# A change to a kernel

A Trainium2 kernel in Tile. Each change is traced through the code before it is run; then its result is given, and at the end why.

## The inputs

From the reference program:

~~~python
D_MODEL = 1024
BATCH = 1
SEQ = 512
DEPTH = 2
PLE_DIM = 256
HEAD_DIM = 64
N_Q_HEADS = 16
N_KV_HEADS = 4
Q_PER_KV = N_Q_HEADS // N_KV_HEADS
WINDOW = 128
BLOCK = 128
ROPE_THETA = 10000.0
ATT_Q = N_Q_HEADS * HEAD_DIM
ATT_KV = N_KV_HEADS * HEAD_DIM
RW_HEADS = 16
RW_HEAD = 64
RW_DIM = RW_HEADS * RW_HEAD
DECAY_RANK = 64
ICLR_RANK = 64
GATE_RANK = 160
RW_SHIFT_COLS = 3 * RW_DIM + DECAY_RANK + ICLR_RANK + GATE_RANK
D_IN = ATT_Q + 2 * ATT_KV + RW_SHIFT_COLS + 2 * D_MODEL
FFN_DIM = 2816
CONV_W = 3
NORM_EPS = 1e-6
GN_EPS = 64e-5
kernel_name = 'hybrid_swa_sink_rwkv7_convffn_ple'
_drawn_inputs = setup_inputs
def setup_inputs(seed: int = 0) -> dict:
    key = jax.random.key(seed)
    ks = iter(jax.random.split(key, 40))
    def nrm(shape, scale):
        return jax.random.normal(next(ks), shape, jnp.float32) * scale
    def gain(n):
        return 1.0 + nrm((DEPTH, n), 0.05)
    L = DEPTH
    return {
        'x': nrm((BATCH, SEQ, D_MODEL), 1.0),
        'p': nrm((DEPTH, BATCH, SEQ, PLE_DIM), 1.0),
        'positions': jnp.broadcast_to(jnp.arange(SEQ, dtype=jnp.int32)[None], (BATCH, SEQ)),
        'norm_mix_pre': gain(D_MODEL),
        'w_in': nrm((L, D_MODEL, D_IN), D_MODEL ** -0.5),
        'att_sinks': nrm((L, N_Q_HEADS), 0.5),
        'w_o_att': nrm((L, ATT_Q, D_MODEL), ATT_Q ** -0.5),
        'rw_mu': jax.random.uniform(next(ks), (L, RW_SHIFT_COLS), jnp.float32),
        'rw_w0': nrm((L, RW_DIM), 0.5),
        'rw_w2': nrm((L, DECAY_RANK, RW_DIM), DECAY_RANK ** -0.5),
        'rw_a0': nrm((L, RW_DIM), 0.5),
        'rw_a2': nrm((L, ICLR_RANK, RW_DIM), ICLR_RANK ** -0.5),
        'rw_g2': nrm((L, GATE_RANK, RW_DIM), GATE_RANK ** -0.5),
        'rw_k_k': 0.85 + nrm((L, RW_DIM), 0.1),
        'rw_k_a': 1.0 + nrm((L, RW_DIM), 0.1),
        'rw_r_k': nrm((L, RW_HEADS, RW_HEAD), 0.1),
        'rw_gn_w': gain(RW_DIM),
        'rw_gn_b': nrm((L, RW_DIM), 0.01),
        'w_o_rw': nrm((L, RW_DIM, D_MODEL), RW_DIM ** -0.5),
        'w_out': nrm((L, D_MODEL, D_MODEL), D_MODEL ** -0.5),
        'norm_mix_post': gain(D_MODEL),
        'norm_ffn_pre': gain(D_MODEL),
        'w_up': nrm((L, D_MODEL, 2 * FFN_DIM), D_MODEL ** -0.5),
        'conv_w': nrm((L, CONV_W, 2 * FFN_DIM), CONV_W ** -0.5),
        'conv_b': nrm((L, 2 * FFN_DIM), 0.01),
        'w_down': nrm((L, FFN_DIM, D_MODEL), FFN_DIM ** -0.5),
        'norm_ffn_post': gain(D_MODEL),
        'w_ple': nrm((L, PLE_DIM, D_MODEL), PLE_DIM ** -0.5),
        'w_ple_gate': nrm((L, D_MODEL, D_MODEL), D_MODEL ** -0.5),
        'norm_ple': gain(D_MODEL),
    }
def setup_inputs(seed=0):
    import zlib
    import numpy as np
    out = dict(_drawn_inputs(seed))
    spreads = {}
    factors = {'att_sinks': 4.558, 'rw_gn_b': 5.219, 'conv_b': 4.903}
    for name, (base, spread) in spreads.items():
        noise = np.random.default_rng([zlib.crc32(name.encode()), seed]).standard_normal(out[name].shape)
        drawn = base * np.exp(spread * noise) if base else spread * noise
        out[name] = __import__('jax').numpy.asarray(drawn.astype(out[name].dtype))
    for name, factor in factors.items():
        out[name] = (out[name] * factor).astype(out[name].dtype)
    return out
~~~

## The kernel

This version passes the check below. Parts that the changes do not touch are left out, as marked.

~~~python
from contextlib import ExitStack
import numpy as np
import concourse.bass as bass
import concourse.tile as tile
from concourse import mybir
from concourse._compat import with_exitstack
from concourse.masks import make_identity
F32 = mybir.dt.float32
F32R = mybir.dt.float32r
I32 = mybir.dt.int32
AF = mybir.ActivationFunctionType
ALU = mybir.AluOpType
AX = mybir.AxisListType
PSUM = bass.MemoryType.PSUM
DRAM = bass.MemoryType.DRAM
P = 128
T = 512
DM = 1024
KT = DM // P
C = 64
NC = T // C
NB = T // P
TH = T // 2
PRIO = 3000
HALVES = (slice(0, TH), slice(TH, T))
FF = 2816
FT = FF // P
NORM_EPS = 1e-6
GN_EPS = 64e-5
DECAY = float(np.exp(-0.5))
NEG = -1e30
RSQRT_SEED = 1597463007.0
V_NAMES = [
# ... lines 34 to 38 left out
V_OFF = {}
# ... lines 40 to 43 left out
NV = _o
class Ctx:
    pass
class Trunk:
    def __init__(self, ctx, tc, a, out, L, dbg):
# ... lines 49 to 51 left out
        self.cls = "x"
        self.pre = {}
        self.lo_eng = nc.vector
        self.const = ctx.enter_context(tc.tile_pool(name="const", bufs=1))
        self.wpool = ctx.enter_context(tc.tile_pool(name="wpool", bufs=1))
        self.small = ctx.enter_context(tc.tile_pool(name="small", bufs=4))
        self.sp = ctx.enter_context(tc.tile_pool(name="spool", bufs=1))
        self.psm = ctx.enter_context(tc.tile_pool(name="psm", bufs=1, space=PSUM))
        self.pst = ctx.enter_context(tc.tile_pool(name="pst", bufs=2, space=PSUM))
        self.pss = ctx.enter_context(tc.tile_pool(name="pss", bufs=3, space=PSUM))
        self.dram = ctx.enter_context(tc.tile_pool(name="dram", bufs=1, space=DRAM))
        const = self.const
        self.ident = const.tile([P, P], F32, name="ident")
        make_identity(nc, self.ident)
        self.ones1 = const.tile([P, 1], F32, name="ones1")
        nc.vector.memset(self.ones1, 1.0)
    def constants(self):
        nc, const, ident = self.nc, self.const, self.ident
        self.blockones = const.tile([P, P], F32, name="blockones")
# ... lines 71 to 73 left out
        self.ind2 = const.tile([P, 2], F32, name="ind2")
# ... lines 75 to 77 left out
        self.smask = const.tile([P, T], F32, name="smask")
        nc.gpsimd.memset(self.smask, 1.0)
        nc.gpsimd.memset(self.smask.rearrange("p (c t) -> p c t", t=C)[:, :, 0:1], 0.0)
        self.amask = const.tile([P, P], F32, name="amask")
# ... lines 82 to 87 left out
        self.ST = [const.tile([P, 2, 2, 64], F32, name=f"ST{i}") for i in range(2)]
        for t_ in self.ST:
            nc.gpsimd.memset(t_, 0.0)
    def att_constants(self, ap):
        nc = self.nc
        self.tmask = ap.tile([P, 2 * P], F32, name="tmask")
        nc.gpsimd.memset(self.tmask, 0.0)
        nc.gpsimd.affine_select(out=self.tmask, in_=self.tmask, pattern=[[-1, 2 * P]], base=P,
                                channel_multiplier=1, compare_op=ALU.is_ge, fill=NEG)
        nc.gpsimd.affine_select(out=self.tmask, in_=self.tmask, pattern=[[1, 2 * P]], base=-1,
                                channel_multiplier=-1, compare_op=ALU.is_ge, fill=NEG)
    def dump(self, name, ap, idx=None):
        if name in self.dbg:
            self.nc.sync.dma_start(self.dbg[name] if idx is None else self.dbg[name][idx], ap)
    def PM(self, cls="m"):
        if cls == "x":
            self.nx = (self.nx + 1) % 3
            cls = "mmf"[self.nx]
        return self.psm.tile([P, T], F32, name="p" + cls, tag="p" + cls, bufs={"m": 2, "f": 1}[cls])
    def PT(self, name="tp"):
        return self.pst.tile([P, T], F32, name=name, tag="tp")
    def PS(self, name="sc"):
        return self.pss.tile([P, T], F32, name=name, tag="sc")
    def dma(self, out, in_):
        return self.nc.sync.dma_start(out=out, in_=in_)
    def act(self, out, in_, func=AF.Copy, **kw):
        return self.nc.scalar.activation(out=out, in_=in_, func=func, **kw)
    def tt(self, out, in0, in1, op):
        return self.nc.vector.tensor_tensor(out=out, in0=in0, in1=in1, op=op)
    def ts(self, out, in0, s1, s2=None, op0=ALU.mult, op1=ALU.add):
        return self.nc.vector.tensor_scalar(out=out, in0=in0, scalar1=s1, scalar2=s2, op0=op0, **({} if s2 is None else {"op1": op1}))
    def stt(self, out, in0, s, in1, op0, op1):
        return self.nc.vector.scalar_tensor_tensor(out=out, in0=in0, scalar=s, in1=in1, op0=op0, op1=op1)
    def load_w(self, src, kn, width=P, cls="m", low=None):
        if cls == "x":
            self.nw = (self.nw + 1) % 2
            cls = "mf"[self.nw]
        nb = {"m": (2, 3, 3), "f": (1, 2, 2)}[cls]
        w = self.wpool.tile([P, kn, width], F32, name="w", tag="w" + cls, bufs=nb[0])
        self.dma(w, src)
        wh = self.wpool.tile([P, kn, width], F32R, name="wh", tag="wh" + cls, bufs=nb[1])
        self.act(wh, w)
        if low is not None:
            for lw in low:
                self.lo_eng.tensor_tensor(out=wh[lw], in0=w[lw], in1=wh[lw].bitcast(F32), op=ALU.subtract)
            kn = low[0][1].start
            if kn == 0:
                return wh, None
            w, wh_ = w[:, :kn], wh
            wh = wh[:, :kn]
        wl = self.wpool.tile([P, kn, width], F32R, name="wl", tag="wl" + cls, bufs=nb[2])
        self.lo_eng.tensor_tensor(out=wl, in0=w, in1=wh.bitcast(F32), op=ALU.subtract)
        return (wh if low is None else wh_), wl
    def raw_w(self, src, width, A):
        res = []
        n, k0 = src.shape[1], 0
        while k0 < n:
            kn = min(4, n - k0)
            w = A("raw").rearrange("p (k x) -> p k x", k=4)[:, :kn, :width]
            self.last_raw = self.dma(w, src[:, k0:k0 + kn, :]).ins
            res.append(w)
            k0 += kn
        return res
    def split_raw(self, raws, A):
        res = []
        for w in raws:
            kn, width = w.shape[1:]
            wh, wl = (A(x, F32R).rearrange("p (k x) -> p k x", k=4)[:, :kn, :width] for x in ("kwh", "kwl"))
            self.act(wh, w)
            self.lo_eng.tensor_tensor(out=wl, in0=w, in1=wh.bitcast(F32), op=ALU.subtract)
            res += [(wh[:, k], wl[:, k]) for k in range(kn)]
        return res
    def load_wk(self, src, width=P):
        res = []
        n = src.shape[1]
        for k0 in range(0, n, 4):
            kn = min(4, n - k0)
            wh, wl = self.load_w(src[:, k0:k0 + kn, :], kn, width, self.cls)
            res += [(wh[:, k], wl[:, k]) for k in range(kn)]
        return res
    def proj_half(self, ps, ws, act, hs):
        n = len(act)
        for k in range(n):
            self.mm3(ps[:, hs], ws[k], tuple(x[:, hs] for x in act[k]), k == 0, k == n - 1)
    def lead(self, jobs, act, A):
        raws = [self.raw_w(src, width, A) for _, src, width in jobs]
        yield
        out = []
        for i, (key, src, width) in enumerate(jobs):
            ps = self.PS("lead") if i < 3 else self.PM("m")
            out.append((key, ps, width, self.split_raw(raws[i], A)))
            self.proj_half(ps[:width], out[-1][3], act, HALVES[0])
        yield
        for key, ps, width, ws in out:
            self.proj_half(ps[:width], ws, act, HALVES[1])
        self.pre = {key: ps for key, ps, _, _ in out}
        yield
    def split(self, src, hi, lo):
        self.act(hi, src)
        self.tt(lo, src, hi.bitcast(F32), ALU.subtract)
        return hi, lo
    def mm3(self, ps, lhs, rhs, start, stop):
        (wh, wl), (ah, al) = lhs, rhs
        mm = self.nc.tensor.matmul
        mm(ps, wh, ah, start=start, stop=False)
        mm(ps, wh, al, start=False, stop=False)
        mm(ps, wl, ah, start=False, stop=stop)
    def proj(self, src, act, width=P, cls=None, key=None):
        if key in self.pre:
            return self.pre.pop(key)
        cls = cls or self.cls
        ps = self.PM(cls)
        n, k0 = len(act), 0
        while k0 < n:
            kn = min(4, n - k0)
            wh, wl = self.load_w(src[:, k0:k0 + kn, :], kn, width, cls)
            for k in range(kn):
                self.mm3(ps[:width], (wh[:, k], wl[:, k]), act[k0 + k], k0 + k == 0, k0 + k == n - 1)
            k0 += kn
        return ps
    def rsqrt(self, v, shape, name):
        y = self.small.tile(shape, F32, name=name + "y")
        self.ts(y.bitcast(I32), v.bitcast(I32), -0.5, RSQRT_SEED)
        t = self.small.tile(shape, F32, name=name + "t")
        for _ in range(3):
            self.tt(t, y, y, ALU.mult)
            self.stt(t, t, -0.5, v, ALU.mult, ALU.mult)
            self.stt(y, t, 1.5, y, ALU.add, ALU.mult)
        return y
    def rstd_half(self, acc, eps, hs):
        nc = self.nc
        ps = self.PT("ssq")
        for b in range(2):
            nc.tensor.matmul(ps[:, b:b + 1], acc[:, hs.start + b * P:hs.start + (b + 1) * P], self.ones1, start=b == 0, stop=b == 1)
        v = self.small.tile([P, 2], F32, name="nv")
        self.ts(v, ps[:, 0:2], 1.0 / DM, eps)
        y = self.rsqrt(v, [P, 2], "nr")
        pb = self.PT("rstd")
        for b in range(2):
            nc.tensor.matmul(pb[:, b * P:(b + 1) * P], y[:, b:b + 1].broadcast_to([P, P]), self.ident, start=True, stop=True)
        return pb[:, 0:TH]
    def addsq(self, acc, src, hs, first, N, eng=None):
        if first:
            return self.act(acc[:, hs], src, AF.Square)
        q = N("sq")
        i = self.act(q[:, hs], src, AF.Square)
        (eng or self.nc.vector).tensor_tensor(out=acc[:, hs], in0=acc[:, hs], in1=q[:, hs], op=ALU.add)
        return i
    def pre_sq(self, xs, N, hs):
        acc = N("acc")
        for k in range(KT):
            i = self.addsq(acc, xs[k][:, hs], hs, k == 0, N)
        self.last_sq = i.ins
        return acc
    def pre_norm(self, xs, acc, g, N, hb, hs):
        rs = self.rstd_half(acc, NORM_EPS, hs)
        for k in range(KT):
            t = N("hn")
            self.stt(t[:, hs], xs[k][:, hs], g[:, k:k + 1], rs, ALU.mult, ALU.mult)
            hi, lo = (x[:, hs] for x in hb[k])
            self.last_hi = self.act(hi, t[:, hs]).ins
            self.tt(lo, t[:, hs], hi.bitcast(F32), ALU.subtract)
    def post_norm(self, ys, acc, g, eps, xs, hs):
        rs = self.rstd_half(acc, eps, hs)
        for k in range(KT):
            self.stt(ys[k][:, hs], ys[k][:, hs], g[:, k:k + 1], rs, ALU.mult, ALU.mult)
            self.nc.gpsimd.tensor_tensor(out=xs[k][:, hs], in0=xs[k][:, hs], in1=ys[k][:, hs], op=ALU.add)
    def dt(self, name, n=DM):
        return self.dram.tile([n, T], F32, name=name)
    @staticmethod
    def row(t, k):
        return t[k * P:(k + 1) * P, :]
    @staticmethod
    def alloc(pool, tag, bufs):
        def f(name, dt=F32):
            return pool.tile([P, T], dt, name=name, tag=tag, bufs=bufs)
        return f
    def load_vec(self, l):
        vec = self.const.tile([P, NV], F32, name="vec", bufs=1)
        self.dma(vec, self.a["vecs"][l])
        def vv(n):
            o, c = V_OFF[n]
            return vec[:, o:o + c]
        self.vv = vv
    def derived(self, n, s1, s2, name):
        t = self.const.tile([P, V_OFF[n][1]], F32, name=name, bufs=1)
        self.ts(t, self.vv(n), s1, s2)
        return t
    def shift(self, ps, n, col, t, parts=P):
        mu = self.vv("mu_" + n)[:parts, col:col + 1]
        self.act(t[:parts], ps[:parts], scale=self.om[n][:parts, col:col + 1])
        self.stt(t[:parts, 1:], ps[:parts, :T - 1], mu, t[:parts, 1:], ALU.mult, ALU.add)
        return t
    def trig(self, N, csd):
        nc = self.nc
        freq = self.const.tile([P, 2], F32, name="freq")
# ... lines 284 to 291 left out
        c3 = float(np.float32(2 * np.pi - c1 - c2))
        for x, (off, add) in enumerate(((0.0, 0.0), (0.25, float(np.pi / 2)))):
            kr, ki, rr = N("kr"), N("ki", I32), N("rr")
            self.ts(kr, ang, float(1 / (2 * np.pi)), off)
            nc.vector.tensor_copy(out=ki, in_=kr)
            nc.vector.tensor_copy(out=kr, in_=ki)
            self.stt(rr, kr, -c1, ang, ALU.mult, ALU.add)
            self.stt(rr, kr, -c2, rr, ALU.mult, ALU.add)
            self.stt(rr, kr, -c3, rr, ALU.mult, ALU.add)
            if add:
                self.ts(rr, rr, add, op0=ALU.add)
            self.ts(rr, rr, 3.1415925, -3.1415925, ALU.min, ALU.max)
            self.act(rr, rr, AF.Sin)
            if x == 0:
                self.ts(rr, rr, freq[:, 1:2])
            self.dma(self.row(csd, x), rr)
    def lora(self, l, N, W):
        a, h = self.a, self.h
        wa = self.shift(self.proj(a["w_wa"][l], h, key="wa"), "wa", 0, N("wa"))
        self.act(wa[0:64], wa[0:64], AF.Tanh)
        self.wa = []
        lo = W("wal", F32R)
        for rows in (slice(0, 64), slice(64, 128)):
            hh = W("wah", F32R)
            for r2 in (slice(0, 64), slice(64, 128)):
                self.act(hh[r2], wa[rows])
            self.tt(lo[rows], wa[rows], hh[rows].bitcast(F32), ALU.subtract)
            self.wa.append((hh, lo[rows], rows))
        sg = []
        for i, parts in enumerate((P, 32)):
            t = self.shift(self.proj(a["w_g1" if i == 0 else "w_g2"][l], h, width=parts, key="g%d" % i), "g", i, N("sg"), parts)[:parts]
            self.act(t, t, AF.Tanh, scale=0.5)
            self.ts(t, t, 1.0, 0.5, ALU.add, ALU.mult)
            if i == 0:
                sg.append(self.split(t, N("sgh", F32R), N("sgl", F32R)))
            else:
                st = N("sgs", F32R)
                self.act(st[0:32], t)
                self.act(st[64:96], t)
                self.tt(st[32:64], t, st[0:32].bitcast(F32), ALU.subtract)
                sg.append(st[0:96])
        self.gd = self.dt(f"gd{l}")
        for j in range(8):
            gw = self.load_w(a["w_g"][l, j], 2, low=((slice(64, 96), slice(1, 2)),))
            gp = self.PM()
            self.mm3(gp, (gw[0][:, 0], gw[1][:, 0]), sg[0], True, False)
            self.nc.tensor.matmul(gp, gw[0][0:96, 1], sg[1], start=False, stop=True)
            g = N("g")
            self.act(g, gp)
            self.dma(self.row(self.gd, j), g)
    def attention(self, l, ap, N, F):
        nc, a, h, small = self.nc, self.a, self.h, self.small
        Q, V, O = self.alloc(ap, "Q", 10), self.alloc(ap, "V", 2), self.alloc(ap, "O", 8)
        cosT, sinT = (self.alloc(ap, "cs", 2)(n) for n in ("cosT", "sinT"))
        self.dma(sinT, self.row(self.csd, 0))
        self.dma(cosT, self.row(self.csd, 1))
        def rope(ps, early=False):
            q, t = Q("q"), N("qs")
            if early:
                self.act(q, ps)
                ps = q
            for b in range(4):
                self.act(t[b * 32:b * 32 + 32], ps[(b ^ 1) * 32:(b ^ 1) * 32 + 32])
            self.tt(q, ps, cosT, ALU.mult)
            self.tt(t, t, sinT, ALU.mult)
            self.tt(q, q, t, ALU.add)
            return q
        kT = [rope(self.proj(a["w_k_att"][l, j], h, key="k%d" % j), True) for j in range(2)]
        vps = [self.PM() for _ in range(2)]
        for kq in range(4):
            wv = self.load_w(a["w_v_att"][l, :, kq * 2:(kq + 1) * 2, :], 2, 256)
            for tt in range(NB):
                o_ = vps[tt // 2][:, (tt % 2) * 256:(tt % 2 + 1) * 256]
                for k2 in range(2):
                    hh, hl = (x[:, tt * P:(tt + 1) * P] for x in h[kq * 2 + k2])
                    first = kq == 0 and k2 == 0 and tt % 2 == 0
                    last = kq == 3 and k2 == 1 and tt % 2 == 1
                    nc.tensor.matmul(o_, hh, wv[0][:, k2], start=first, stop=False)
                    nc.tensor.matmul(o_, hh, wv[1][:, k2], start=False, stop=False)
                    nc.tensor.matmul(o_, hl, wv[0][:, k2], start=False, stop=last)
        vt = [V("vt").rearrange("p (b x) -> p b x", b=2) for _ in range(2)]
        for i in range(2):
            self.act(vt[i], vps[i].rearrange("p (b x) -> p b x", b=2))
        qT = []
        self.atd = self.dt(f"atd{l}")
        sink = self.vv("sink").rearrange("p (g i) -> p g i", g=2)
        live = []
        for gp in range(2):
            for j in range(4):
                qT.append(rope(self.proj(a["w_q"][l, gp * 4 + j], h)))
                self.dump("qT", qT[-1], gp * 4 + j)
            o = [O("o") for _ in range(4)]
            for n in range(NB):
                live.append(self.attend(gp, n, qT, kT, vt, o, sink[:, gp], N))
                next(live[-1])
                if len(live) > 1:
                    next(live[-2]); next(live[-2])
                    live = live[-1:]
        for it in live:
            for _ in it:
                pass
        self.tad = self.dt(f"tad{l}")
        self.gate(l, "w_ga", F, self.tad)
    def att_out(self, l, F, o_act):
        self.mad = self.dt(f"mad{l}")
        for m in range(KT):
            t = F("ta")
            self.dma(t, self.row(self.tad, m))
            ps = self.proj(self.a["w_oa"][l, m], o_act)
            self.stt(t, t, 1.0, ps, ALU.add, ALU.mult)
            self.dma(self.row(self.mad, m), t)
    def attend(self, gp, n, qT, kT, vt, o, sink, N):
        nc, small = self.nc, self.small
        kb = [n] if n == 0 else [n - 1, n]
        KW = P * len(kb)
        tm = self.tmask[:, P:] if n == 0 else self.tmask
        mx = small.tile([P, 8], F32, name="mx")
        sm = [N("sm") for _ in range(4)]
        for ih in range(2):
            for par in range(2):
                r_ = slice(par * 64, par * 64 + 64)
                sc = self.PT("scores")
                for x in range(2):
                    i = 2 * ih + x
                    scv = sc[:, x * 256:x * 256 + KW]
                    nc.tensor.matmul(scv, qT[gp * 4 + i][r_, n * P:(n + 1) * P], kT[gp][r_, kb[0] * P:(n + 1) * P],
                                     start=True, stop=True)
                for x in range(2):
                    i = 2 * ih + x
                    c_ = 2 * i + par
                    scv = sc[:, x * 256:x * 256 + KW]
                    nc.vector.tensor_tensor_reduce(out=sm[i][:, par * 256:par * 256 + KW], in0=scv, in1=tm, scale=1.0,
                                                   scalar=NEG, op0=ALU.add, op1=ALU.max, accum_out=mx[:, c_:c_ + 1])
        m_, nm, es, den, rec = (small.tile([P, 8], F32, name=x) for x in ("m_", "nm", "es", "den", "rec"))
        self.stt(m_, mx, 0.125, sink, ALU.mult, ALU.max)
        self.ts(nm, m_, -1.0)
        self.tt(es, sink, m_, ALU.subtract)
        yield
        self.act(es, es, AF.Exp)
        vs = [(2 * i + par, sm[i][:, par * 256:par * 256 + KW]) for i in range(4) for par in range(2)]
        for c_, v_ in vs:
            self.act(v_, v_, AF.Exp, scale=0.125, bias=nm[:, c_:c_ + 1], accum_out=den[:, c_:c_ + 1])
        self.tt(den, den, es, ALU.add)
        nc.vector.reciprocal(out=rec, in_=den)
        for c_, v_ in vs:
            self.ts(v_, v_, rec[:, c_:c_ + 1])
        yield
        ov = self.PS("ov")
        for par in range(2):
            pts = []
            for b in range(len(kb)):
                tp = self.PS("pT")
                for i in range(4):
                    nc.tensor.transpose(tp[:, i * P:(i + 1) * P], sm[i][:, par * 256 + b * P:par * 256 + (b + 1) * P], self.ident)
                pt = N("pt")
                self.act(pt, tp)
                pts.append(pt)
            g_ = (2 * gp + par) * 64
            for b in range(len(kb)):
                nc.tensor.matmul(ov[par * 64:par * 64 + 64], vt[kb[b] // 2][:, kb[b] % 2, g_:g_ + 64], pts[b],
                                 start=b == 0, stop=b == len(kb) - 1)
        for i in range(4):
            self.act(o[i][:, n * P:(n + 1) * P], ov[:, i * P:(i + 1) * P])
        if n == NB - 1:
            for i in range(4):
                self.dump("o", o[i], gp * 4 + i)
                self.dma(self.row(self.atd, gp * 4 + i), o[i])
        yield
    def rwkv(self, l, rp):
        self.od = []
        R = Ctx()
        R.T = self.alloc(rp, "T", 7)
        R.U = self.alloc(rp, "U", 3)
        self.scr = rp.tile([64, 2, 256], F32, name="scr")
        R.rp = rp
        self.bvd = self.dt(f"bvd{l}")
        R.yact = []
        for grp in range(4):
            self.rwkv_group(l, grp, R)
        return R
    def rwkv_prep(self, l, j, gi, R, X2, DC, ssp, nd):
        nc, a, h, vv, dv, rp = self.nc, self.a, self.h, self.vv, self.dv, R.rp
        NP_ = 32
        c1 = slice(j, j + 1)
        Tm = R.T
        q = Ctx()
        def ch(t):
            return t.rearrange("p (c t) -> p c t", t=C)
        k = self.shift(self.proj(a["w_k"][l, j], h), "k", j, Tm("k"))
        wa2 = self.load_w(a["w_wa2"][l, j], 2, low=((slice(64, 128), slice(0, 1)), (slice(0, 64), slice(1, 2))))
        th, ta = Tm("thw"), Tm("tha")
        for i, (t, n) in enumerate(((th, "w0h"), (ta, "a0h"))):
            px = self.PM()
            hh, lo, rows = self.wa[i]
            nc.tensor.matmul(px, wa2[0][:, i], hh, start=True, stop=False)
            nc.tensor.matmul(px, wa2[0][rows, i], lo, start=False, stop=True)
            self.act(t, px, AF.Tanh, scale=0.5, bias=dv[n][:, c1])
        self.ts(th, th, 1.0, op0=ALU.add)
        D, Di = Tm("D"), Tm("Di")
        nc.vector.tensor_tensor_scan(Di, self.smask, th, 0.0, op0=ALU.mult, op1=ALU.add)
        self.act(D, Di, AF.Exp, scale=-0.5 * DECAY)
        self.act(Di, Di, AF.Exp, scale=0.5 * DECAY)
        nc.gpsimd.tensor_copy(out=DC[:, gi], in_=ch(D)[:, :, C - 1])
        q.AR = rp.tile([P, NC, 2, C], F32, name="AR", tag="AR", bufs=4)
        av, rv = q.AR[:, :, 0, :], q.AR[:, :, 1, :]
        bk = [rp.tile([P, T], F32, name="bk", tag="bk", bufs=4) for _ in range(2)]
        def bkv(x, hf):
            return bk[hf].rearrange("p (c x t) -> p c x t", x=2, t=C)[:, :, x, :]
# ... lines 500 to 522 left out
        q.AM = [rp.tile([P, NC, P], F32, name="AM", tag="AM", bufs=8) for _ in range(2)]
# ... lines 524 to 536 left out
        for hf in range(2):
# ... lines 538 to 543 left out
            t = rp.tile([P, 4, P], F32, name="bkT", tag="bkT", bufs=6)
# ... lines 545 to 552 left out
        for par in range(2):
# ... lines 554 to 558 left out
    def rwkv_inverse(self, l, grp, R, pairs, ssp, nd):
        nc, rp, small = self.nc, R.rp, self.small
        G, NP_ = 2, 32
        NB_ = 2 * NP_
        zd = self.dram.tile([NB_, 32, 32], F32, name=f"zd{l}_{grp}")
        Z = [rp.tile([P, 2 * NC, 64], F32, name="Z", tag="Z", bufs=4) for _ in range(G)]
# ... lines 565 to 567 left out
        rs = small.tile([P, 32], F32, name="rs", bufs=2)
# ... lines 569 to 609 left out
    def rwkv_group(self, l, grp, R):
        nc, rp, small, vv = self.nc, R.rp, self.small, self.vv
        G = 2
        X2 = rp.tile([P, 4, 2, G, 2, 64], F32, name="X2", tag="X2", bufs=2)
        ssp = small.tile([P, 32], F32, name="ssp", bufs=2)
        DC = small.tile([P, G, NC], F32, name="DC")
        nd = self.dram.tile([64, 32, 32], F32, name=f"nd{l}_{grp}")
        pairs = [self.rwkv_prep(l, grp * G + gi, gi, R, X2, DC, ssp, nd) for gi in range(G)]
        Z = self.rwkv_inverse(l, grp, R, pairs, ssp, nd)
        st = None
        Y = []
        gh = [(gi, hh) for gi in range(G) for hh in range(2)]
        for c in range(NC):
            cp, par = c // 2, c % 2
            if c % 4 == 0:
                Y.append(rp.tile([P, 2, G, 2, 64], F32, name="Y", tag="Y", bufs=3))
# ... lines 626 to 634 left out
            rsb = self.scr[0:64, c % 2]
            nc.vector.tensor_copy(out=rsb, in_=xs[0:64, 0:G * P])
            uh = self.PS("uh")
            for gi, hh in gh:
                o_ = (gi * 2 + hh) * 64
                nc.tensor.matmul(uh[0:64, o_:o_ + 64], Z[gi][0:64, hh * NC + c, :], rsb[:, o_:o_ + 64], start=True, stop=True)
            nc.vector.tensor_copy(out=X2[0:64, cp, par].rearrange("p g h x -> p (g h x)"), in_=uh[0:64, 0:G * P])
            if c < NC - 1:
                sp_ = self.PS("sp")
                for gi, hh in gh:
                    nc.tensor.matmul(sp_[hh * 64:hh * 64 + 64, gi * 64:gi * 64 + 64], pairs[gi].bkT[c // 4][:, c % 4, hh * 64:hh * 64 + 64],
                                     X2[:, cp, par, gi, hh], start=True, stop=True)
            for n, (gi, hh) in enumerate(gh):
                nc.tensor.matmul(xv[64:128, gi, hh], pairs[gi].AM[hh][:, c, 64:128], X2[:, cp, par, gi, hh],
                                 start=c == 0 and n == 0, stop=n == 3)
            if c < NC - 1:
                ns = self.ST[c % 2]
                if c > 0:
                    nc.gpsimd.tensor_tensor(out=ns, in0=st, in1=DC[:, :, c:c + 1].rearrange("p g (h o) -> p g h o", o=1).broadcast_to([P, G, 2, 64]), op=ALU.mult)
                for hh in range(2):
                    rows = slice(hh * 64, hh * 64 + 64)
                    src = sp_[rows, 0:G * 64].rearrange("p (g x) -> p g x", g=G)
                    if c > 0:
                        self.tt(ns[rows, :, hh], src, ns[rows, :, hh], ALU.add)
                    else:
                        nc.vector.tensor_copy(out=ns[rows, :, hh], in_=src)
                st = ns
            self.act(Y[c // 4][par * 64:par * 64 + 64, cp % 2].rearrange("p g h x -> p (g h x)"), xs[64:128, 0:G * P])
        for hf in range(2):
            yv = Y[hf].rearrange("p c g h x -> p (c g h) x")
            sm, vr = small.tile([P, 8], F32, name="gsum"), small.tile([P, 8], F32, name="gvar")
            nc.vector.tensor_reduce(out=sm, in_=yv, op=ALU.add, axis=AX.X)
            self.ts(sm, sm, 1.0 / 64)
            def b8(t):
                return t.rearrange("p (c o) -> p c o", o=1).broadcast_to([P, 8, 64])
            self.tt(yv, yv, b8(sm), ALU.subtract)
            sq = rp.tile([P, 8, 64], F32, name="gsq", tag="U", bufs=3)
            self.act(sq, yv, AF.Square)
            nc.vector.tensor_reduce(out=vr, in_=sq, op=ALU.add, axis=AX.X)
            self.ts(vr, vr, 1.0 / 64, GN_EPS)
            self.tt(yv, yv, b8(self.rsqrt(vr, [P, 8], "gr")), ALU.mult)
        for gi in range(G):
            j = grp * G + gi
            c1 = slice(j, j + 1)
            yt = self.PS("yt")
            for cp in range(4):
                nc.tensor.transpose(yt[:, cp * P:(cp + 1) * P], Y[cp // 2][:, cp % 2, gi].rearrange("p h x -> p (h x)"), self.ident)
            bv, g, o = R.U("bv"), R.U("g"), R.U("yo")
            self.dma(bv, self.row(self.bvd, j))
            self.dma(g, self.row(self.gd, j))
            self.act(o, yt, AF.Identity, scale=vv("gn_w")[:, c1], bias=vv("gn_b")[:, c1])
            self.tt(o, o, bv, ALU.add)
            self.tt(o, o, g, ALU.mult)
            self.dma(self.row(self.yrd, j), o)
    def gate(self, l, name, F, dst, nf=KT):
        for m in range(KT):
            ps = self.proj(self.a[name][l, m], self.h, cls="f" if m < nf else "x")
            t = F("gt")
            self.act(t, ps, AF.Tanh, scale=0.5)
            self.dma(self.row(dst, m), t)
    def run(self):
        nc, tc, a = self.nc, self.tc, self.a
        row = self.row
        H = self.alloc(self.sp, "H", 16)
        F = self.alloc(self.sp, "F", 3)
        self.csd = self.dt("csd", 2 * P)
        x_src = [row(a["xT"], k) for k in range(KT)]
        self.load_vec(0)
        xstack = ExitStack()
        xpool = xstack.enter_context(tc.tile_pool(name="x0", bufs=1))
        N = self.alloc(xpool, "N", 40)
        x0 = xpool.tile([P, KT, T], F32, name="x0")
        for hs in HALVES:
            self.dma(x0[:, :, hs], a["xT"].rearrange("(k p) t -> p k t", p=P)[:, :, hs])
        xs = [x0[:, k] for k in range(KT)]
        tail = lambda hs: None
        for l in range(self.L):
            vv = self.vv
            if l > 0:
                self.load_vec(l)
            hb = self.h = h = [(H("hh", F32R), H("hl", F32R)) for _ in range(KT)]
            jobs = [("wa", a["w_wa"][l], P), ("g0", a["w_g1"][l], P), ("g1", a["w_g2"][l], 32)]
            jobs += [("k%d" % j, a["w_k_att"][l, j], P) for j in range(2)]
            ld = self.lead(jobs, h, N)
            next(ld)
            for hs in HALVES:
                with tc.high_priority(offset=PRIO):
                    tail(hs)
                    self.pre_norm(xs, self.pre_sq(xs, N, hs), self.vv("pre"), N, hb, hs)
                next(ld)
            if l > 0:
                xd = self.dt(f"xd{l}")
                for k in range(KT):
                    self.dma(row(xd, k), xs[k])
                x_src = [row(xd, k) for k in range(KT)]
            for k in range(KT):
                self.dump("h", h[k][0].bitcast(F32), k)
            xstack.close()
            vv = self.vv
# ... lines 734 to 737 left out
            self.yrd = self.dt(f"yrd{l}")
            self.cls = "m"
            self.lo_eng = nc.gpsimd
            wst = ExitStack()
            WA = self.alloc(wst.enter_context(tc.tile_pool(name=f"wa{l}", bufs=1)), "WA", 3)
            with tc.tile_pool(name=f"att{l}", bufs=1) as ap:
                N = self.alloc(ap, "N", 26)
                if l == 0:
                    self.constants()
                self.att_constants(ap)
                with tc.issue_after(self.last_hi):
                    self.lora(l, N, WA)
                    if l == 0:
                        self.trig(N, self.csd)
                    self.attention(l, ap, N, F)
            rst = ExitStack()
            rp = rst.enter_context(tc.tile_pool(name=f"rw{l}", bufs=1))
            R = self.rwkv(l, rp)
# ... lines 756 to 758 left out
            for j in range(8):
                t = R.T("o")
                self.dma(t, row(self.atd, j))
                o_act.append(self.split(t, H("oh", F32R), H("ol", F32R)))
            self.cls = "x"
            self.att_out(l, F, o_act)
            yact = []
            tags = ["T"] * 7 + ["bk"] * 4 + ["bkT"] * 5
            bufs = {"T": 7, "bk": 4, "bkT": 6}
            for j in range(8):
                t = F("yr")
                self.dma(t, row(self.yrd, j))
                hi, lo = (rp.tile([P, T], F32R, name="yr", tag=tags[2 * j + x], bufs=bufs[tags[2 * j + x]]) for x in range(2))
                yact.append(self.split(t, hi, lo))
                self.dump("yrw", hi.bitcast(F32), j)
            self.cls = "x"
            self.lo_eng = nc.vector
            mixed = []
            for m in range(KT):
                ps = self.proj(a["w_or"][l, m], yact)
                tb, mt = F("tb"), F("mt")
                self.dma(tb, row(self.tbd, m))
                self.dma(mt, row(self.mad, m))
                self.stt(tb, tb, 1.0, ps, ALU.add, ALU.mult)
                self.tt(tb, tb, mt, ALU.add)
                mixed.append(self.split(tb, H("mh", F32R), H("ml", F32R)))
            rst.close()
            wst.close()
            xstack = ExitStack()
            fp = xstack.enter_context(tc.tile_pool(name=f"ff{l}", bufs=1))
            N = self.alloc(fp, "G", 64)
            def lin(src, act, As, evac):
                n = KT - len(As)
                acc = N("acc")
                ys = [N("yo") for _ in range(KT)]
                self.res = ys, acc
                def done(m, ps, hs):
                    sq = evac(ys[m][:, hs], ps[:, hs], m, hs)
                    self.addsq(acc, sq, hs, m == 0, N)
                for m in range(n):
                    done(m, self.proj(src(m), act), slice(0, T))
                raws = [A and self.raw_w(src(n + i), P, A) for i, A in enumerate(As)]
                yield
                ws = [A and self.split_raw(raws[i], A) for i, A in enumerate(As)]
                for hs in HALVES:
                    for i in range(len(As)):
                        ps = self.PM("x") if i < 3 or hs is HALVES[0] else self.PS("half")
                        self.proj_half(ps, ws[i] or self.load_wk(src(n + i)), act, hs)
                        done(n + i, ps, hs)
                    if hs is HALVES[0]:
                        yield
                yield
            def copy(y, ps, m, hs):
                self.act(y, ps)
                return ps
            ed = self.dt(f"ed{l}")
            pa = []
            for k in range(2):
                t = F("p")
                self.dma(t, a["pT"][l, k * P:(k + 1) * P, :])
                pa.append(self.split(t, N("ph", F32R), N("pl", F32R)))
            wo = lin(lambda m: a["w_out"][l, m], mixed, [N] * 4, copy)
            next(wo)
            xs = []
            for k in range(KT):
                t = N("x")
                self.dma(t, x_src[k])
                xs.append(t)
            hb = h = [(N("hh", F32R), N("hl", F32R)) for _ in range(KT)]
            ld = self.lead([(m, a["w_up"][l, m], P) for m in (0, FT, 1, FT + 1, 2)], h, N)
            next(ld)
            next(wo)
            self.lo_eng = nc.gpsimd
            for hs in HALVES:
                with tc.high_priority(offset=PRIO):
                    self.post_norm(*self.res, vv("post"), 4 * NORM_EPS, xs, hs)
                    acc = self.pre_sq(xs, N, hs)
                if hs is HALVES[0]:
                    with tc.issue_after(self.last_sq):
                        next(wo)
                with tc.high_priority(offset=PRIO):
                    self.pre_norm(xs, acc, vv("fpre"), N, hb, hs)
                next(ld)
            for m in range(KT):
                ps = self.proj(a["w_ple"][l, m], pa, cls="f")
                t = F("e")
                self.act(t, ps)
                self.dma(row(ed, m), t)
            self.lo_eng = nc.vector
            for k in range(KT):
                self.dump("x1", xs[k], k)
            xm = self.dt(f"xm{l}")
            for k in range(KT):
                self.dma(row(xm, k), xs[k])
            with tc.issue_after(self.last_hi):
                u = self.ffn(l, h, N)
            xs = []
            for k in range(KT):
                t = N("x")
                x_dma = self.dma(t, row(xm, k)).ins
                xs.append(t)
            for _ in lin(lambda m: a["w_dn"][l, m], u, [None], copy):
                pass
            dn = self.res
            xa = [(N("xh", F32R), N("xl", F32R)) for _ in range(KT)]
            def ple(y, ps, m, hs):
                tg = N("tg")
                self.dma(y, row(ed, m)[:, hs])
                self.act(tg[:, hs], ps, AF.Tanh, scale=0.5)
                self.stt(y, tg[:, hs], 1.0, y, ALU.add, ALU.mult)
                return y
            pg = lin(lambda m: a["w_pg"][l, m], xa, [H] * 4 + [N] * 4, ple)
            with tc.issue_after(x_dma):
                next(pg)
            for hs in HALVES:
                with tc.high_priority(offset=PRIO):
                    self.post_norm(*dn, vv("fpost"), NORM_EPS, xs, hs)
                    for k in range(KT):
                        hi, lo = (x[:, hs] for x in xa[k])
                        self.act(hi, xs[k][:, hs])
                        self.tt(lo, xs[k][:, hs], hi.bitcast(F32), ALU.subtract)
                next(pg)
# ... lines 881 to 883 left out
            gp = self.const.tile([P, KT], F32, name="gple", bufs=1)
            nc.gpsimd.tensor_copy(out=gp, in_=vv("ple"))
            def tail(hs, ys=ys, acc=acc, gp=gp, xs=xs):
                self.post_norm(ys, acc, gp, 4 * NORM_EPS, xs, hs)
        for hs in HALVES:
# ... lines 889 to 894 left out
        def conv(m):
            ps = self.proj(a["w_up"][l, m], h, key=m)
            t = N("cv")
            self.act(t, ps, AF.Identity, scale=vv("cw2")[:, m:m + 1], bias=vv("cb")[:, m:m + 1])
            self.stt(t[:, 1:], ps[:, :T - 1], vv("cw1")[:, m:m + 1], t[:, 1:], ALU.mult, ALU.add)
            self.stt(t[:, 2:], ps[:, :T - 2], vv("cw0")[:, m:m + 1], t[:, 2:], ALU.mult, ALU.add)
            return t
# ... lines 902 to 909 left out
@with_exitstack
def trunk(ctx, tc, a, out, L=2, dbg=None):
    Trunk(ctx, tc, a, out, L, dbg).run()
IN_NAMES = ["xT", "pT", "positions", "freq", "vecs", "w_wa", "w_g1", "w_g2", "w_wa2", "w_g", "w_k_att", "w_v_att", "w_q",
            "w_ga", "w_gb", "w_oa", "w_or", "w_k", "w_r", "w_v", "w_out", "w_up", "w_dn", "w_ple", "w_pg"]
def layout(inp):
    i = {k: np.asarray(v) for k, v in inp.items()}
    L = i["w_in"].shape[0]
    def tiles(w, width=P):
        l_, k_, n_ = w.shape
        r = w.reshape(l_, k_ // P, P, n_ // width, width).transpose(0, 3, 2, 1, 4)
        return np.ascontiguousarray(r)
    def cols(v):
        return v.reshape(L, -1, P).transpose(0, 2, 1)
# ... lines 924 to 930 left out
    d["freq"] = np.ascontiguousarray(np.stack([np.tile(f, 4), np.tile(sg, 2)], 1))
# ... lines 932 to 936 left out
    d["w_q"] = tiles(q[:, :, perm])
# ... lines 938 to 968 left out
def kernel(**inputs):
# ... lines 970 to 974 left out
    for name in IN_NAMES:
        arr = np.ascontiguousarray(d[name])
        arrays[f"in_{name}_dram"] = arr
        aps[name] = nc.dram_tensor(f"in_{name}_dram", arr.shape, mybir.dt.from_np(arr.dtype), kind="ExternalInput").ap()
    out = nc.dram_tensor("out_0_dram", (DM, T), F32, kind="ExternalOutput").ap()
# ... lines 980 to 984 left out
~~~

## The check

Each version is built for the chip and then run in the instruction-level simulator with its race detector on. The run must end, and the outputs must be finite and agree with the reference within bounds. A version can fail by a data race, a semaphore race, a deadlock, NaN or inf, wrong values, a read of memory that it has not written, or a refusal by the build. The simulator fills memory that was never written with NaN and refuses most reads of bytes that still belong to an earlier tile. Tile gives a tile its slot at its first write; tiles of one tag take their slots in the order in which the code first writes them, while other ready work may be reordered; a deadlock over slots is found when the kernel is built.

## Change 1, to the kernel above

~~~diff
--- before.py
+++ after.py
@@ -341,12 +341,12 @@
             self.dma(self.row(self.gd, j), g)
     def attention(self, l, ap, N, F):
         nc, a, h, small = self.nc, self.a, self.h, self.small
-        Q, V, O = self.alloc(ap, "Q", 10), self.alloc(ap, "V", 2), self.alloc(ap, "O", 8)
+        Q, K, V, O = self.alloc(ap, "Q", 16), self.alloc(ap, "K", 6), self.alloc(ap, "V", 2), self.alloc(ap, "O", 8)
         cosT, sinT = (self.alloc(ap, "cs", 2)(n) for n in ("cosT", "sinT"))
         self.dma(sinT, self.row(self.csd, 0))
         self.dma(cosT, self.row(self.csd, 1))
         def rope(ps, early=False):
-            q, t = Q("q"), N("qs")
+            q, t = N("q"), N("qs")
             if early:
                 self.act(q, ps)
                 ps = q
@@ -356,7 +356,27 @@
             self.tt(t, t, sinT, ALU.mult)
             self.tt(q, q, t, ALU.add)
             return q
+        def lows(par):
+            return slice(64 - par * 64, 128 - par * 64)
+        def stack(q):
+            res = []
+            for par in range(2):
+                r_, s_ = slice(par * 64, par * 64 + 64), Q("qs", F32R)
+                self.act(s_[r_], q[r_])
+                self.tt(s_[lows(par)], q[r_], s_[r_].bitcast(F32), ALU.subtract)
+                res.append(s_)
+            return res
+        def keys(k):
+            kl, res = K("kl", F32R), []
+            for par in range(2):
+                r_, s_ = slice(par * 64, par * 64 + 64), K("kk", F32R)
+                self.act(s_[r_], k[r_])
+                self.act(s_[lows(par)], k[r_])
+                self.tt(kl[r_], k[r_], s_[r_].bitcast(F32), ALU.subtract)
+                res.append((s_, kl[r_]))
+            return res
         kT = [rope(self.proj(a["w_k_att"][l, j], h, key="k%d" % j), True) for j in range(2)]
+        kT = [keys(k) for k in kT]
         vps = [self.PM() for _ in range(2)]
         for kq in range(4):
             wv = self.load_w(a["w_v_att"][l, :, kq * 2:(kq + 1) * 2, :], 2, 256)
@@ -378,8 +398,9 @@
         live = []
         for gp in range(2):
             for j in range(4):
-                qT.append(rope(self.proj(a["w_q"][l, gp * 4 + j], h)))
-                self.dump("qT", qT[-1], gp * 4 + j)
+                q = rope(self.proj(a["w_q"][l, gp * 4 + j], h))
+                self.dump("qT", q, gp * 4 + j)
+                qT.append(stack(q))
             o = [O("o") for _ in range(4)]
             for n in range(NB):
                 live.append(self.attend(gp, n, qT, kT, vt, o, sink[:, gp], N))
@@ -414,8 +435,10 @@
                 for x in range(2):
                     i = 2 * ih + x
                     scv = sc[:, x * 256:x * 256 + KW]
-                    nc.tensor.matmul(scv, qT[gp * 4 + i][r_, n * P:(n + 1) * P], kT[gp][r_, kb[0] * P:(n + 1) * P],
-                                     start=True, stop=True)
+                    qs, (kh, kl) = qT[gp * 4 + i][par][:, n * P:(n + 1) * P], kT[gp][par]
+                    ks = slice(kb[0] * P, (n + 1) * P)
+                    nc.tensor.matmul(scv, qs, kh[:, ks], start=True, stop=False)
+                    nc.tensor.matmul(scv, qs[r_], kl[:, ks], start=False, stop=True)
                 for x in range(2):
                     i = 2 * ih + x
                     c_ = 2 * i + par
~~~

### Trace

1. The hunks, in order.
 - Pool lines: tag `Q` goes from 10 to 16 slots, and a new tag `K` has 6. Both hold [128,512] tiles of 2 KiB per partition.
 - `rope`: `q` moves from tag `Q` to tag `N` (26 slots).
 - New `lows`, `stack` and `keys`: F32R tiles on `Q` and `K`, written by ScalarE and VectorE. `kT` becomes a list of pairs of (`s_`, `kl[r_]`).
 - The query loop: `q` is dumped, then `stack(q)` is appended to `qT`.
 - `attend`: one F32 matmul per `scv` becomes two F32R matmuls in the same `sc` bank.

2. Does the att pool still fit? Growth is 6 + 6 slots, 24 KiB. The new pool is N 52 + Q 32 + K 12 + V 4 + O 16 + cs 4 + tmask 1 = 121 KiB. Beside it stand const, wpool, small, sp and `WA`. The `rw` pool opens after `ap` closes, with `wst` still open, so it has those same neighbours. Its printed tags give T 14, U 6, scr 2, AR 16, bk 8, AM 32, bkT 12, Z 16, X2 16, Y 6 = 128 KiB before any left-out line. That pool builds in the passing version and is larger than 121 KiB. Space holds.

3. Are there enough slots on `Q` and `K`? `stack` takes two `Q` tiles per query tile: 4 in `j`, 2 in `gp`, so 8 x 2 = 16, each written once in a slot of its own. `keys` takes one `kl` and two `kk` per key tile, 3 x 2 = 6. No slot on either tag is reused within a layer, so no release has to be waited for. The att pool is closed right after `self.attention`, within the layer.

4. Can `q` in `N` be overwritten early, or deadlock the tag? In the early pair, `q` and `t` for two key tiles make 4 `N` tiles, all read by `keys` immediately after. For queries, each `q` is read by the dump and by `stack` before the next `rope`, and later code holds only the stacks. The longest-lived `N` tiles are the `sm` of an attend that straddles the two groups. From the first `sm` of (gp 0, n 3), the writes run: 4 `sm`, 4 `pt` of n 2, then 4 x (`qs`, `q`) = 8, then 4 `sm` of (gp 1, n 0), then 4 `pt` of n 3. That is 24 against 26 slots. In the middle of a group the span is 4 `sm`, 4 `pt`, 4 `sm`, 4 `pt` = 16. Every tile's last reader comes in program order before the 26th later allocation, so no wait points forward. The non-early branch writes `t` before `q`, which only swaps the order of two slots.

5. What do the stacked tiles hold? For par 0, `r_` is 0:64 and `lows(0)` is `slice(64, 128)`; for par 1, `r_` is 64:128 and `lows(1)` is `slice(0, 64)`. `self.act(s_[r_], q[r_])` puts the rounded high part in its own rows, and the subtraction puts the remainder in the opposite rows. All 128 rows of each `s_` are written. In `keys`, two activations put the same rounded high part in both halves, so `s_` is full too. `kl[r_]` is written for 0:64 in the first trip and 64:128 in the second, and each pair keeps only its own written half.

6. Does the sum equal the old product? Full contraction over 128 rows with `kh` in both halves: qhi·khi + qlo·khi. The second matmul contracts `qs[r_]`, the high half, with `kl[r_]`: qhi·klo. Only qlo·klo is dropped, the same term `mm3` drops in every projection. The row order of the halves does not matter, because `kh` is the same in both. Head mapping: old `qT[gp*4+i][r_]` against `kT[gp][r_]`; new `[par]` on both sides selects those same rows. Columns are unchanged: 128 queries, and `ks` from `kb[0]*P` to `(n+1)*P`, which is 0:128 at n 0, 0:256 at n 1 and 256:512 at n 3. Values agree to far below an ordinary bound.

7. PSUM flags: `sc` is one 2 KiB bank holding two groups at columns 0 and 256. The order is x 0 start, x 0 accumulate, x 1 start, x 1 accumulate. The Trainium skill's PSUM page says a `first_mm` clears the bits of the whole bank but not the data; the x 0 group is already finished when x 1 starts, so nothing of it is added afterwards. The second matmul of each group finds its own columns' bits set and adds. Both matmuls of a group write all 128 output partitions, so every quadrant is covered.

8. Could the 128-row and 64-row matmuls collide in one bank? The PSUM page warns of different row tiles of one tiling mode writing one bank together. Within one `sc`, the partial-row matmuls all use the same `r_`, since `par` takes a fresh `self.PT("scores")`. The others occupy all rows of the array, including those of `r_`, so there are no two disjoint row tiles in the bank. The TensorE page also has MATMULs start and complete in program order. The VectorE read of the bank is ordered by Tile.

9. Operand rules. `qs[r_]` and `kl[:, ks]` both start at partition 0 or 64, so the row position agrees. Stationary width is 128, moving width 128 or 256, output at most one bank. Both sides are F32R, and each operand was rounded by a write into an F32R tile. The VectorE subtractions read `q[r_]` and `s_[r_]` from one start quadrant, so the two-quadrant hang condition of the VectorE page is not met; output at the other half is a 64-partition range from a quadrant boundary. ScalarE's shifted write 0:64 to 64:128 has the shape of `self.act(hh[r2], wa[rows])`.

10. New names: `lows`, `stack`, `keys` and `K` are defined before use. `r_` in `attend` is set in the `par` loop ahead of the matmuls. In group 0 `qT` has 4 entries and indices 0 to 3 are read; in group 1 it has 8 and 4 to 7 are read. Neighbours: the pending attend's later phases read `sm`, `vt` and `o`, never `qT`, so moving `q` leaves them alone. No wait is removed by hand; Tile derives all of them from the accesses.

11. Weighing: the left-out parts (`__init__`, `constants`, `trig`, the rwkv bodies) do not touch the changed buffers. The riskiest new access is the second matmul's accumulation into a bank shared by two groups; `start=False, stop=True` directly after its own `start=True` closes it. The next is `q` in `N`, closed by the immediate `qT.append(stack(q))`. No fault was found, so the forecast is a pass.

Verdict before the run: it passes the check (chance of passing: 90 in 100).

### Result

The version deadlocked.

~~~text
DeadlockException: Deadlock detected!
Tile vec_11800 (needed by I-11801, InstDMACopy from kernel.py::112) is waiting for a slot of tag 'vec' (without tag= or offset=, a tile's tag is its name) of pool 'const' (bufs=1); all of that tag's slots are held by vec_86.
Tile wh_703 (needed by I-704, InstActivation from kernel.py::114) is waiting for a slot of tag 'whm' of pool 'wpool' (bufs=3); all of that tag's slots are held by wh_658, wh_673, wh_688.
Tile w_731 (needed by I-732, InstDMACopy from kernel.py::112) is waiting for a slot of tag 'wm' of pool 'wpool' (bufs=2); all of that tag's slots are held by w_701, w_716.
Tile pm_663 (needed by I-664, InstMatmult from kernel.py::192) is waiting for a slot of tag 'pm' (without tag= or offset=, a tile's tag is its name) of pool 'psm' (bufs=2); all of that tag's slots are held by pm_304, pm_337.
Tile w_6283 (needed by I-6284, InstDMACopy from kernel.py::112) is waiting for a slot of tag 'wf' of pool 'wpool' (bufs=1); all of that tag's slots are held by w_6243.
Tile wh_6245 (needed by I-6246, InstActivation from kernel.py::114) is waiting for a slot of tag 'whf' of pool 'wpool' (bufs=2); all of that tag's slots are held by wh_6125, wh_6205.
If the tiles on a line above must be live at the same time, raise bufs= for their tag or give some of them another tag.
  line 1003, in kernel: with tile.TileContext(nc) as tc:
~~~

## Trying a fix

The `pm` line is the root: `pm_663`, first written in `mm3`, finds both slots held by `pm_304` and `pm_337`. `lead` gives its jobs 3 and 4, `k0` and `k1`, to `self.PM("m")`; they are released once `rope(..., True)` has copied them with `self.act(q, ps)`. `pm_663` is most likely the first `gp` of `lora`. Change 1 put that `q` on tag `N`, on which `lora` writes its eight `g` tiles earlier in the code. First writes of a tag keep code order, so `q` waits for `g`, `g` for `gp`, and `gp` for `q`. Waiting weights and `vec` follow. Trace step 4 counted lifetimes, not this order. The early copy needs a tag `lora` never writes; `Q` was that tag. Query `q` tiles take no lead bank and can stay in `N`.

~~~diff
--- before.py
+++ after.py
@@ -347,5 +347,5 @@
         self.dma(cosT, self.row(self.csd, 1))
         def rope(ps, early=False):
-            q, t = N("q"), N("qs")
+            q, t = (Q if early else N)("q"), N("qs")
             if early:
                 self.act(q, ps)
~~~

The two early copies are the first tiles of `Q`, so they can empty both banks before `lora` needs one. `Q` then gets 2 + 16 = 18 tiles over 16 slots; the last query's two stacks reuse the key copies' slots, whose last readers are in `keys`, earlier in the code. No space is added. In `N` the straddling span stays 24 of 26. The remaining risk is a second fault hidden by the deadlock, such as space or the F32R scores. Chance of passing: 88 in 100.

The patched version passed the check.

The run confirms that the early copy's tag set off the deadlock, and that 16 `Q` slots, space and the F32R scores pass; the patched version was not run on a chip. The patch cures the fault for the check. It gives up the move of the two key copies to `N`, and the last two stacks now reuse their `Q` slots. How the `vec` and `wf` lines follow from the fault is not shown.

## Why change 1 failed

The rule stands in "The check" above: tiles of one tag are first written in the order in which the code writes them, so a first write also waits for whatever the earlier first writes on that tag need. Before the change the early copy was a `Q` tile. `lora` writes no `Q` tile, so the copy could run ahead of its loop and release both banks.

On a chip. The build stops while the instructions are being ordered, so no program exists and nothing reaches a chip.

The trace in hindsight. Step 4 went wrong: "so no wait points forward". It counted only how far apart `N` tiles are reused (24 of 26 slots, a correct count) and began at the ropes. It never asked what had to be written on `N` before the early `q`, nor what that copy releases.

The printed code shows both: `self.lora(l, N, WA)` precedes `self.attention(l, ap, N, F)` and shares its `N`, and `lead` leaves two `PM("m")` tiles open where `"m": 2` allows no third.

Step 10's "moving `q` leaves them alone" looked only at attend's readers, and step 11's claim that `qT.append(stack(q))` closes `q` in `N` covers the queries, not the two keys. Step 4's "all read by `keys` immediately after" is also loose: `keys` reads only the two `q`, while each `t` is read last inside `rope`; the fault does not turn on this. Step 11 says that the left-out parts, `trig` among them, do not touch the changed buffers. That is wrong of `trig`: it is handed the same `N`, and its printed line `kr, ki, rr = N("kr"), N("ki", I32), N("rr")` puts more first writes on that tag ahead of the early `q`. The cycle above does not need them.

The slot totals of steps 2 and 3 recount correctly for the failing version. In the patched version `Q` takes 18 tiles over its 16 slots, so step 3's "No slot on either tag is reused" no longer holds there, and the run shows that this reuse is harmless. The numerics of steps 5 to 8 were first run in the patched version, where the outputs stayed within the check's bounds.

To carry over. When a tile whose write empties a held slot, here a PSUM bank, moves to another pool tag, list every earlier first write on the new tag and check that none of them needs, directly or through other waits, the slot being emptied. Counting free slots of that tag does not answer this.
